# A change to a kernel

A Trainium2 kernel in raw Bass. Each change is traced through the code before it is run; then its result is given, and at the end why.

## The inputs

From the reference program:

~~~python
D_MODEL = 1024
BATCH = 1
SEQ = 512
DEPTH = 1
LRU_WIDTH = D_MODEL // 2
LRU_HEADS = 8
LRU_HEAD_DIM = LRU_WIDTH // LRU_HEADS
CONV_WIDTH = 4
LRU_C = 8.0
POOL_WIDTH = D_MODEL // 2
POOL_WINDOWS = (2, 4, 8, 16)
POOL_GROUPS = len(POOL_WINDOWS)
POOL_GROUP_DIM = POOL_WIDTH // POOL_GROUPS
MIX_WIDTH = LRU_WIDTH + POOL_WIDTH
IN_WIDTH = 2 * LRU_WIDTH + POOL_WIDTH
N_EXPERTS = 32
TOP_K = 4
D_EXPERT = D_MODEL
SWIGLU_LIMIT = 7.0
SWIGLU_ALPHA = 1.702
EXPERT_BLOCK = 256
NORM_EPS = 1e-6
kernel_name = "hybrid_rglru_pool_moe_adaln"
_drawn_inputs = setup_inputs
def setup_inputs(seed: int = 0) -> dict:
    key = jax.random.key(seed)
    ks = jax.random.split(key, 28)
    f32 = jnp.float32
    nrm = lambda k, shape, s: jax.random.normal(k, shape, f32) * s
    gain = lambda k: 1.0 + 0.05 * jax.random.normal(k, (DEPTH, D_MODEL), f32)
    u = jax.random.uniform(ks[13], (DEPTH, LRU_WIDTH), f32, minval=0.9, maxval=0.999)
    p = u ** (1.0 / LRU_C)
    lru_lambda = jnp.log(p) - jnp.log1p(-p)
    return {
        "x": nrm(ks[0], (BATCH, SEQ, D_MODEL), 1.0),
        "c": nrm(ks[1], (BATCH, D_MODEL), 1.0),
        "w_ada": nrm(ks[2], (DEPTH, D_MODEL, 6 * D_MODEL), D_MODEL ** -0.5),
        "b_ada": nrm(ks[3], (DEPTH, 6 * D_MODEL), 0.02),
        "norm_mix_pre": gain(ks[4]),
        "norm_mix_post": gain(ks[5]),
        "w_in": nrm(ks[6], (DEPTH, D_MODEL, IN_WIDTH), D_MODEL ** -0.5),
        "conv_w": nrm(ks[7], (DEPTH, CONV_WIDTH, LRU_WIDTH), CONV_WIDTH ** -0.5),
        "conv_b": nrm(ks[8], (DEPTH, LRU_WIDTH), 0.02),
        "gate_a_w": nrm(ks[9], (DEPTH, LRU_HEADS, LRU_HEAD_DIM, LRU_HEAD_DIM), LRU_HEAD_DIM ** -0.5),
        "gate_a_b": nrm(ks[10], (DEPTH, LRU_WIDTH), 0.02),
        "gate_x_w": nrm(ks[11], (DEPTH, LRU_HEADS, LRU_HEAD_DIM, LRU_HEAD_DIM), LRU_HEAD_DIM ** -0.5),
        "gate_x_b": nrm(ks[12], (DEPTH, LRU_WIDTH), 0.02),
        "lru_lambda": lru_lambda,
        "pool_w": nrm(ks[14], (DEPTH, POOL_GROUPS, POOL_GROUP_DIM, POOL_GROUP_DIM), POOL_GROUP_DIM ** -0.5),
        "pool_b": nrm(ks[15], (DEPTH, POOL_WIDTH), 0.02),
        "pool_scale": 1.0 + 0.05 * jax.random.normal(ks[16], (DEPTH, POOL_WIDTH), f32),
        "w_out": nrm(ks[17], (DEPTH, MIX_WIDTH, D_MODEL), MIX_WIDTH ** -0.5),
        "norm_ffn_pre": gain(ks[18]),
        "norm_ffn_post": gain(ks[19]),
        "router_w": nrm(ks[20], (DEPTH, D_MODEL, N_EXPERTS), D_MODEL ** -0.5),
        "router_b": nrm(ks[21], (DEPTH, N_EXPERTS), 0.01),
        "expert_w1": nrm(ks[22], (DEPTH, N_EXPERTS, D_MODEL, 2 * D_EXPERT), D_MODEL ** -0.5),
        "expert_b1": nrm(ks[23], (DEPTH, N_EXPERTS, 2 * D_EXPERT), 0.02),
        "expert_w2": nrm(ks[24], (DEPTH, N_EXPERTS, D_EXPERT, D_MODEL), D_EXPERT ** -0.5),
        "expert_b2": nrm(ks[25], (DEPTH, N_EXPERTS, D_MODEL), 0.02),
    }
def setup_inputs(seed=0):
    import zlib
    import numpy as np
    out = dict(_drawn_inputs(seed))
    spreads = {}
    factors = {'gate_a_b': 5.559,
     'gate_x_b': 4.89,
     'pool_b': 3.29,
     'router_b': 3.249,
     'expert_b1': 5.988,
     'expert_b2': 8.0}
    for name, (base, spread) in spreads.items():
        noise = np.random.default_rng([zlib.crc32(name.encode()), seed]).standard_normal(out[name].shape)
        drawn = base * np.exp(spread * noise) if base else spread * noise
        out[name] = __import__('jax').numpy.asarray(drawn.astype(out[name].dtype))
    for name, factor in factors.items():
        out[name] = (out[name] * factor).astype(out[name].dtype)
    return out
~~~

## The kernel

This version passes the check below. Parts that the changes do not touch are left out, as marked.

~~~python
import concourse.bass as bass
from concourse import mybir
from contextlib import ExitStack
def hybrid_layer(nc, x, c, w_ada, b_ada, norm_mix_pre, norm_mix_post, w_in, conv_w, conv_b, gate_a_w, gate_a_b,
                 gate_x_w, gate_x_b, lru_lambda, pool_w, pool_b, pool_scale, w_out, norm_ffn_pre, norm_ffn_post,
                 router_w, router_b, expert_w1, expert_b1, expert_w2, expert_b2, out):
    fp32, i32, u32 = mybir.dt.float32, mybir.dt.int32, mybir.dt.uint32
    ALU, ACT, AX = mybir.AluOpType, mybir.ActivationFunctionType, mybir.AxisListType
    P = 128
    T, D = x.shape[1], x.shape[2]
    TT = T // P
    KT = D // P
    E, F2 = expert_w1.shape[1], expert_w1.shape[3]
    F = F2 // 2
    TOPK = 4
    FT = w_in.shape[2] // P // 3
    CONV = conv_w.shape[1]
    LRU_C, EPS, LIMIT, ALPHA = 8.0, 1e-6, 7.0, 1.702
    J = 4
    H = 32
    QW = D // J
    QM = QW // P
    UW = F2 // J
    N2 = 2
    HW = D // N2
    YP = N2 * H
    STEPS_MAX = T * TOPK // (2 * H) + E
    NQ = 2 * STEPS_MAX + 4
    EMPTY = 1 << 20
    PADC, PADP = CONV - 1, 15
    h_rows = nc.dram_tensor("h_rows", (T * J, QW), fp32).ap()
    y_rows = nc.dram_tensor("y_rows", (T * TOPK * N2, HW), fp32).ap()
# ... lines 33 to 40 left out
    with ctx:
        def sb(name, shape, dt=fp32):
            return ctx.enter_context(nc.sbuf_tensor(name, shape, dt))
        def sem(name):
            return ctx.enter_context(nc.semaphore(name))
        def sems(name, n):
            return [sem(f"{name}{i}") for i in range(n)]
        W1 = sb("W1", [P, 2, KT, F2])
        W2 = sb("W2", [P, KT, D])
        OV = sb("OV", [P, 6656])
        x1 = sb("x1", [P, TT, D])
        gate_f_bc = sb("gate_f_bc", [P, D])
        ident = sb("ident", [P, P])
# ... lines 54 to 57 left out
        stat = sb("stat", [P, 8, TT])
        router_bias = sb("router_bias", [P, E])
        def carver(area):
            at = [0]
            def take(*shape):
                n = 1
                for size in shape:
                    n *= size
                v = area[:, at[0]:at[0] + n]
                at[0] += n
                assert at[0] <= area.shape[1], (at[0], area.shape)
                if len(shape) > 1:
                    names = "abcd"[:len(shape)]
                    v = v.rearrange(f"p ({' '.join(names)}) -> p {' '.join(names)}", **dict(zip(names, shape)))
                return v
            return take
        def flat(v):
            return v.rearrange("p a b -> p (a b)")
        HALF = KT // 2
        A_lo, A_hi = flat(W1[:, 0, 0:HALF, :]), flat(W1[:, 0, HALF:KT, :])
        B_lo, B_hi = flat(W1[:, 1, 0:HALF, :]), flat(W1[:, 1, HALF:KT, :])
        ADA_RING, AK = 3, 2
        take = carver(A_lo)
# ... lines 81 to 85 left out
        lru_c = take(8, FT)
        pool_pb = take(FT)
        c_sig = take(KT)
        take = carver(A_hi)
# ... lines 90 to 99 left out
        take = carver(B_lo)
        mixb = take(2, D)
        junk = take(D)
        hn = take(2, D)
        h2T = take(2, KT, P)
        take = carver(B_hi)
        hT = take(KT, T)
# ... lines 107 to 110 left out
        B_HI = B_hi.shape[1]
        router_sb = carver(B_hi[:, B_HI - KT * E:])(KT, E)
        vec_rows = carver(B_hi[:, B_HI - KT * E - P:])(P)
        bc = carver(B_hi[:, KT * T:])(3, D)
        TK = TT * TOPK
        take = carver(B_hi)
        slot_val = take(TK, 2, NQ)
        hot_t = take(TK, P)
        hot_e = take(TT, TOPK, E)
        route_tmp = take(TK, E)
        catT = carver(OV)(KT, T)
        xn = carver(OV)(TT, D)
        take = carver(OV[:, KT * T:])
        ada_rows = take(6, QW)
        gain_rows = take(4, QW)
        take = carver(OV[:, KT * T:])
        iota_q = take(NQ)
        iota_t = take(P)
        iota_e = take(E)
        upper = take(P)
        tok_no = take(2, TK)
        j_off = take(2)
        logits = take(TT, E)
        top = take(TT, 8)
        top_i = take(TT, 8).bitcast(u32)
        sel = take(TT, E)
        slot_e = take(TT, E)
        exp_f = take(4, E)
        exp_i = take(3, E).bitcast(i32)
        tk_f = take(4, TK)
        tk_i = take(3, TK).bitcast(i32)
        top_d = take(TT, TOPK)
        top_e = take(TT, TOPK)
        idx_f = take(2 * NQ)
        idx_e = take(2 * NQ)
        take = carver(OV)
        xg = [take(QW), take(QW)]
        xT = take(2, QM, P)
        b1_bc = take(2, UW)
        b2_and_y1 = take(2, HW)
        b2_bc = b2_and_y1[YP:2 * YP]
# ... lines 152 to 156 left out
        idx = take(2, NQ // 2, 2).bitcast(i32)
# ... lines 158 to 161 left out
        bank = [ctx.enter_context(nc.psum_tensor(f"bank{i}", [P, 512], fp32)) for i in range(8)]
        R = 4
        order = [("xT", k) for k in range(KT)] + [("xa", f) for f in range(FT)] + [("xb", f) for f in range(FT)]
        for f in range(FT):
            order += [("r", f), ("i", f), ("ga", f)]
        order += [("pool", f) for f in range(FT)]
        for i in range(TT):
            order += [("mix", i, 0), ("mix", i, 1)]
            if i >= 1:
                order += [("hT", i - 1, 0), ("hT", i - 1, 1), ("logits", i - 1)]
        order += [("hT", TT - 1, 0), ("hT", TT - 1, 1), ("logits", TT - 1)]
        number = {what: n for n, what in enumerate(order)}
        x_in = sems("x_in", TT)
        vec_in = sem("vec_in")
        ada_in = sems("ada_in", ADA_RING)
        win_in = sems("win_in", 2)
        wout_in = sem("wout_in")
# ... lines 179 to 186 left out
        x_sq = sem("x_sq")
        xn_ok = sem("xn_ok")
        vecT_ok = sem("vecT_ok")
        cols_ok = sem("cols_ok")
        c_sig_ok = sem("c_sig_ok")
        c_ok = sem("c_ok")
        lam_abs_ok = sem("lam_abs_ok")
        lam_exp_ok = sem("lam_exp_ok")
        lru_c_ok = sem("lru_c_ok")
        ada_used = sem("ada_used")
        mod_row = sem("mod_row")
# ... lines 198 to 202 left out
        pool_ok = sem("pool_ok")
# ... lines 204 to 206 left out
        gel_sig = sem("gel_sig")
        gel_ok = sem("gel_ok")
        bc_ps = sem("bc_ps")
        bc_ok = sem("bc_ok")
        x1_ok = sem("x1_ok")
        x1_sq = sem("x1_sq")
        hn_ok = sem("hn_ok")
        h_stored = sems("h_stored", 2)
        route_const = sem("route_const")
# ... lines 216 to 220 left out
        slots_ok = sem("slots_ok")
        table_ok = sem("table_ok")
        idx_ok = sem("idx_ok")
# ... lines 224 to 228 left out
        dve_chain = sem("dve_chain")
# ... lines 230 to 262 left out
        COL = {name: CONV * FT + n * FT for n, name in enumerate(
            ("conv_b", "gate_a_b", "gate_x_b", "lru_lambda", "pool_b", "pool_scale", "c"))}
        c_col = cols[:, COL["c"]:COL["c"] + KT]
        gT_bank = [bank[3], bank[6]]
        GELU = 2.0 * (2.0 / 3.141592653589793) ** 0.5
        def u_parts(hf):
            return u_sb[:, hf, :].rearrange("p (n two) -> p n two", two=2)
        def col(name, f):
            return cols[:, COL[name] + f:COL[name] + f + 1]
        def flat3(v):
            return v.rearrange("p a b c -> p (a b c)")
        block = ctx.enter_context(nc.Block())
        def apart(engine):
            engine.sem_inc(apart_n, 1)
        def linker(engine, chain):
            n = [0]
            def link(instruction):
                n[0] += 1
                instruction.then_inc(chain, 1)
                engine.wait_ge(chain, n[0])
            return link
        def load_w1(sp, e, slot, k):
            sp.dma_start(W1[:, slot, k, :], w1_v[bass.ds(e, 1), :, k, :].rearrange("e p n -> p (e n)"))\
                .then_inc(w1_in[slot][k], 16)
        W2_halves = W2[:, :, :].rearrange("p (a k) n -> p a k n", a=2)
        def load_w2(engine, e, c, experts=w2_v):
            for a in range(2):
                k = a * HALF + 2 * c
                src = experts[bass.ds(e, 1), :, k:k + 2, :].rearrange("e p k n -> p (e k) n")
                engine.dma_start(W2_halves[:, a, 2 * c:2 * c + 2, :], src).then_inc(w2_in[c], 16)
        def load_bias(sp, e, slot):
            for j in range(J):
                sp.dma_start(b1_bc[H * j:H * j + H, slot, :], expert_b1[0, bass.ds(e, 1), UW * j:UW * j + UW]
                             .to_broadcast([H, UW])).then_inc(bias_in[slot], 16)
            for n in range(N2):
                sp.dma_start(b2_bc[H * n:H * n + H, slot, :], expert_b2[0, bass.ds(e, 1), HW * n:HW * n + HW]
                             .to_broadcast([H, HW])).then_inc(bias_in[slot], 16)
        BIAS_INC = (J + N2) * 16
        @block.sync
        def _(sp):
            for i in range(TT):
                sp.dma_start(x1[:, i, :], x[0, i * P:(i + 1) * P, :]).then_inc(x_in[i], 16)
            def load_ada(n):
                v, kk = n // (KT // AK), n % (KT // AK)
                if n >= ADA_RING:
                    sp.wait_ge(ada_used, n - ADA_RING + 1)
                sp.dma_start(ada_ring[:, n % ADA_RING, :, :],
                             w_ada_v[:, kk * AK:(kk + 1) * AK, v * D:(v + 1) * D]).then_inc(ada_in[n % ADA_RING], 16)
            def load_win(part, slot):
                sp.dma_start(win_ring[:, slot, :, :], w_in_v[:, :, part * FT * P:(part + 1) * FT * P])\
                    .then_inc(win_in[slot], 16)
            PIECES = KT // AK
# ... lines 315 to 401 left out
        def _(pool):
            link = linker(pool, pool_chain)
            link(nc.gpsimd.memset(ident[:, :], 0.0))
            nc.gpsimd.affine_select(out=ident[:, :], in_=ident[:, :], compare_op=ALU.not_equal, fill=1.0, base=0,
                                    pattern=[[-1, P]], channel_multiplier=1).then_inc(ident_ok, 1)
            nc.gpsimd.memset(ones[:, :], 1.0).then_inc(ident_ok, 1)
            for j in range(J):
                part = slice(H * j, H * j + H)
                src = b_ada[0:1, :].rearrange("a (v q c) -> a q v c", v=6, q=J)[:, j, :, :]
                pool.dma_start(ada_rows[part, :, :], src.to_broadcast([H, 6, QW])).then_inc(rows_in, 16)
                for g, gain in enumerate((norm_mix_pre, norm_mix_post, norm_ffn_pre, norm_ffn_post)):
                    pool.dma_start(gain_rows[part, g, :], gain[0:1, QW * j:QW * j + QW].to_broadcast([H, QW]))\
# ... lines 414 to 421 left out
            pool.dma_start(router_sb, router_w[0].rearrange("(k p) e -> p k e", p=P)).then_inc(router_in, 16)
            pool.dma_start(router_bias[:, :], router_b[0:1, :].to_broadcast([P, E])).then_inc(router_in, 16)
            nc.gpsimd.memset(xb_pad[:, :, 0:PADP], 0.0).then_inc(pads_ok, 1)
            nc.gpsimd.iota(inv_count, [[1, PADP + 1]], base=1, channel_multiplier=0,
                           allow_small_or_imprecise_dtypes=True).then_inc(window_ok, 1)
            pool.wait_ge(pool_const, 1)
            L = T + PADP
            for g in range(FT):
# ... lines 430 to 439 left out
                link(nc.gpsimd.tensor_tensor(p_out[:, 0:w - 1], cur[:, PADP:PADP + w - 1], inv_count[:, 0:w - 1], ALU.mult))
                nc.gpsimd.tensor_tensor(p_out, p_out, xb, ALU.subtract).then_inc(pool_ok, 1)
                pool.wait_ge(pool_ok, g + 1)
            pool.wait_ge(bc_ps, 4)
            IMP = dict(allow_small_or_imprecise_dtypes=True)
            nc.gpsimd.iota(iota_q, [[1, NQ]], base=0, channel_multiplier=0, **IMP).then_inc(route_const, 1)
            nc.gpsimd.iota(iota_t, [[0, J], [1, H]], base=0, channel_multiplier=0, **IMP).then_inc(route_const, 1)
            nc.gpsimd.iota(iota_e, [[1, E]], base=0, channel_multiplier=0, **IMP).then_inc(route_const, 1)
            nc.gpsimd.iota(tok_no[:, 0, :], [[P, TT], [0, TOPK]], base=1, channel_multiplier=1, **IMP)\
                .then_inc(route_const, 1)
            nc.gpsimd.iota(tok_no[:, 1, :], [[P * TOPK, TT], [1, TOPK]], base=1, channel_multiplier=TOPK, **IMP)\
                .then_inc(route_const, 1)
            link(nc.gpsimd.memset(upper, 1.0))
            nc.gpsimd.affine_select(out=upper, in_=upper, compare_op=ALU.is_gt, fill=0.0, base=0,
                                    pattern=[[1, P]], channel_multiplier=-1).then_inc(route_const, 1)
            for i in range(TT):
                pool.wait_ge(hn_ok, i + 1)
                pool.dma_start(h_store[i * P:(i + 1) * P, :], hn[:, i % 2, :]).then_inc(h_stored[i % 2], 16)
            for s in range(2):
                pool.wait_ge(h_stored[s], 16 * TT // 2)
            pool.wait_ge(idx_ok, 1)
            link(nc.gpsimd.memset(xg[0], 0.0))
            link(nc.gpsimd.memset(xg[1], 0.0))
            def gather(step):
                nc.gpsimd.tensor_copy(src_cur[:, :].rearrange("p (a b) -> p a b", a=1), idx[:, 0, bass.ds(step, 1), :])\
                    .then_inc(src_ok, 1)
                pool.wait_ge(src_ok, step + 1)
                apart(pool)
                for hf in range(2):
                    pool.indirect_dma_start(xg[hf], None, h_rows, bass.IndirectOffsetOnAxis(ap=src_cur[:, hf:hf + 1], axis=0),
                                            bounds_check=T * J - 1, oob_is_err=False).then_inc(xg_in, 16)
            def scatter(hf, n, step):
                pool.wait_ge(y_ok[hf], n + 1)
                nc.gpsimd.tensor_copy(dst_cur[hf][:, :].rearrange("p (a b) -> p a b", a=1),
                                      idx[0:YP, 1, bass.ds(step, 1), hf:hf + 1]).then_inc(dst_ok[hf], 1)
                pool.wait_ge(dst_ok[hf], n + 1)
                apart(pool)
                pool.indirect_dma_start(y_rows, bass.IndirectOffsetOnAxis(ap=dst_cur[hf][:, 0:1], axis=0), y_sb[hf], None,
                                        bounds_check=T * TOPK * N2 - 1, oob_is_err=False).then_inc(y_stored[hf], 16)
            NOTHING = NQ // 2 - 1
            for hf in range(2):
                nc.gpsimd.memset(y_sb[hf], 0.0).then_inc(y_ok[hf], 1)
            scatter(1, 0, NOTHING)
            gather(0)
# ... lines 484 to 489 left out
            def scatter_before():
                s = pool.snap(step, min_val=0, max_val=STEPS_MAX)
                at = pool.snap(before, min_val=0, max_val=NOTHING)
                scatter(0, s, at)
                with pool.If(pool.snap(before_halves, min_val=0, max_val=T // H) > 1):
                    n = pool.snap(full, min_val=0, max_val=STEPS_MAX)
                    at = pool.snap(before, min_val=0, max_val=NOTHING)
                    scatter(1, n + 1, at)
                    pool.reg_add(full, full, 1)
# ... lines 499 to 520 left out
        def _(act):
# ... lines 522 to 524 left out
            for v in (conv_b, gate_a_b, gate_x_b, lru_lambda, pool_b, pool_scale):
                vecs.append((at, v[0].rearrange("(f p) -> f p", p=P)))
                at += FT
            vecs.append((at, c[0].rearrange("(k p) -> k p", p=P)))
            for at, v in vecs:
                act.dma_start(vec_rows[at:at + v.shape[0], :], v).then_inc(vec_in, 16)
            act.wait_ge(cols_ok, 1)
            nc.scalar.activation(c_sig, c_col, ACT.Sigmoid).then_inc(c_sig_ok, 1)
            act.wait_ge(lam_abs_ok, 1)
            nc.scalar.activation(lru_c[:, 1, :], lru_c[:, 0, :], ACT.Exp, scale=-1.0).then_inc(lam_exp_ok, 1)
            for i in range(TT):
                act.wait_ge(x_in[i], 16)
                nc.scalar.activation(hT[:, 2 * i:2 * i + 2, :].rearrange("p a b -> p (a b)"), x1[:, i, :], ACT.Square,
                                     accum_out=stat[:, 0, i:i + 1]).then_inc(x_sq, 1)
            roots = [0]
            def root(v):
                roots[0] += 1
                act.wait_ge(ms_ok, roots[0])
                nc.scalar.activation(v, v, ACT.Sqrt).then_inc(rms_ok, 1)
            for i in range(TT):
                root(stat[:, 1, i:i + 1])
            def take_out(what):
                n = number[what]
                act.wait_ge(prod, n + 1)
                return bank[n % R]
            act.wait_ge(mod_col_ok, 1)
            act.wait_ge(x_sq, TT)
            for k in range(KT):
                ps = take_out(("xT", k))
                nc.scalar.activation(hT[:, k, :], ps[:, :], ACT.Identity, bias=mod_col[:, 0, k // QM, k % QM:k % QM + 1],
                                     scale=mod_col[:, 1, k // QM, k % QM:k % QM + 1]).then_inc(evac, 1)
            for f in range(FT):
                ps = take_out(("xa", f))
                if f >= 2:
                    act.wait_ge(conv_ok, f - 1)
                nc.scalar.activation(xa_pad[:, f % 2, PADC:], ps[:, :], ACT.Copy).then_inc(evac, 1)
            act.wait_ge(pads_ok, 1)
            for f in range(FT):
                ps = take_out(("xb", f))
                if f >= 2:
                    act.wait_ge(pool_ok, f - 1)
                nc.scalar.activation(xb_pad[:, f % 2, PADP:], ps[:, :], ACT.Copy).then_inc(evac, 1)
            act.wait_ge(lru_c_ok, 1)
            for f in range(FT):
                ps = take_out(("r", f))
                if f:
                    act.wait_ge(lru_in, 3 * f)
                nc.scalar.activation(rgate, ps[:, :], ACT.Sigmoid, bias=col("gate_a_b", f)).then_inc(evac, 1)
                ps = take_out(("i", f))
                if f >= 2:
                    act.wait_ge(lru_ok, f - 1)
                nc.scalar.activation(igate[:, f % 2, :], ps[:, :], ACT.Sigmoid, bias=col("gate_x_b", f)).then_inc(evac, 1)
                act.wait_ge(evac, number["i", f] + 1)
                nc.scalar.activation(decay[:, f % 2, :], rgate, ACT.Exp, scale=lru_c[:, 5, f:f + 1]).then_inc(lru_in, 1)
                nc.scalar.activation(decay2[:, f % 2, :], rgate, ACT.Exp, scale=lru_c[:, 6, f:f + 1]).then_inc(lru_in, 1)
                nc.scalar.activation(tanh_m[:, f % 2, :], rgate, ACT.Tanh, scale=lru_c[:, 7, f:f + 1]).then_inc(lru_in, 1)
                act.wait_ge(m2_ok, f + 1)
                nc.scalar.activation(tanh_m[:, f % 2, :], tanh_m[:, f % 2, :], ACT.Sqrt).then_inc(root_ok, 1)
                ps = take_out(("ga", f))
                if f >= 2:
                    act.wait_ge(gel_ok, f - 1)
                nc.scalar.activation(ga[:, f % 2, :], ps[:, :], ACT.Copy).then_inc(evac, 1)
                if f >= 1:
                    act.wait_ge(gel_in, f)
                    nc.scalar.activation(gel, gel, ACT.Sigmoid, scale=GELU).then_inc(gel_sig, 1)
            act.wait_ge(gel_in, FT)
            nc.scalar.activation(gel, gel, ACT.Sigmoid, scale=GELU).then_inc(gel_sig, 1)
            for f in range(FT):
                ps = take_out(("pool", f))
                nc.scalar.activation(catT[:, FT + f, :], ps[:, :], ACT.Identity, bias=pool_pb[:, f:f + 1],
                                     scale=col("pool_scale", f)).then_inc(evac, 1)
            bc_to = [bc[:, 0, :], bc[:, 1, :], bc[:, 2, :], gate_f_bc[:, :]]
            mixes = 0
            for what in order[number["mix", 0, 0]:]:
                ps = take_out(what)
                i = what[1]
                if what[0] == "mix":
                    n = what[2]
                    if i >= 2:
                        act.wait_ge(x1_ok, i - 1)
                    link(nc.scalar.activation(junk[:, 0:512], ps[:, :], ACT.Square, accum_out=stat[:, 2 + n, i:i + 1]))
                    nc.scalar.activation(mixb[:, i % 2, n * 512:(n + 1) * 512], ps[:, :], ACT.Copy).then_inc(evac, 1)
                    if n == 1:
                        if i == 0:
                            for v in range(4):
                                act.wait_ge(bc_ps, v + 1)
                                nc.scalar.activation(bc_to[v][:, 0:512], bank[4][:, :], ACT.Copy).then_inc(bc_ok, 1)
                                nc.scalar.activation(bc_to[v][:, 512:D], bank[5][:, :], ACT.Copy).then_inc(bc_ok, 1)
                        root(stat[:, 4, i:i + 1])
                        act.wait_ge(x1_ok, i + 1)
                        nc.scalar.activation(junk, x1[:, i, :], ACT.Square, accum_out=stat[:, 5, i:i + 1])\
                            .then_inc(x1_sq, 1)
                        act.wait_ge(x1_sq, i + 1)
                        root(stat[:, 6, i:i + 1])
                elif what[0] == "hT":
                    n = what[2]
                    nc.scalar.activation(h2T[:, i % 2, n * HALF:(n + 1) * HALF, :].rearrange("p a b -> p (a b)"), ps[:, :],
                                         ACT.Copy).then_inc(evac, 1)
                else:
                    nc.scalar.activation(logits[:, i, :], ps[:, 0:E], ACT.Copy).then_inc(evac, 1)
            act.wait_ge(top_ok, 1)
            nc.scalar.activation(top_e, top_d, ACT.Exp).then_inc(top_exp, 1)
            act.preload_act_table(ACT.Sigmoid)
            def take_xT(s):
                act.wait_ge(xT_ps, s + 1)
                nc.scalar.activation(flat3(xT), bank[2][:, :], ACT.Copy).then_inc(xT_ok, 1)
            def sigmoid(hf, n):
                act.wait_ge(glu_ok[hf], n + 1)
                nc.scalar.activation(act_g[:, hf, :], u_parts(hf)[:, :, 0], ACT.Sigmoid, scale=ALPHA).then_inc(sig_ok[hf], 1)
            def take_gT(hf, n):
                act.wait_ge(gT_ps[hf], n + 1)
                nc.scalar.activation(flat(gT[:, hf, :, :]), gT_bank[hf][:, 0:QW], ACT.Copy).then_inc(gT_ok[hf], 1)
            take_xT(0)
            act.wait_ge(counts_ok, 4)
# ... lines 639 to 675 left out
            for i in range(TT):
                act.wait_ge(y_in[i], 16)
                nc.scalar.activation(fin[:, i, :], y_all[:, i, 0, :], ACT.Copy, scale=gates[:, i, 0:1]).then_inc(y_first, 1)
            for i in range(TT):
                act.wait_ge(f_sum, i + 1)
                nc.scalar.activation(fin_junk, fin[:, i, :], ACT.Square, accum_out=stat[:, 0, i:i + 1]).then_inc(f_sq, 1)
                act.wait_ge(f_sq, i + 1)
                root(stat[:, 1, i:i + 1])
        @block.vector
        def _(dve):
# ... lines 686 to 688 left out
            rms_n = [0]
            def rstd(dst, src, link=link):
                rms_n[0] += 1
                TS(dst, src, 1.0 / D, EPS, ALU.mult, ALU.add).then_inc(ms_ok, 1)
                dve.wait_ge(rms_ok, rms_n[0])
                link(nc.vector.reciprocal(dst, dst))
            dve.wait_ge(vecT_ok, 1)
            nc.vector.tensor_copy(cols, bank[7][:, 0:48]).then_inc(cols_ok, 1)
            dve.wait_ge(cols_ok, 1)
            lam = cols[:, COL["lru_lambda"]:COL["lru_lambda"] + FT]
            STT(lru_c[:, 0, :], lam, -1.0, lam, ALU.mult, ALU.max).then_inc(lam_abs_ok, 1)
            dve.wait_ge(c_sig_ok, 1)
            link(TTo(c_sig, c_sig, c_col, ALU.mult))
            nc.vector.tensor_copy(c_rep, c_sig.unsqueeze(2).to_broadcast([P, KT, H])).then_inc(c_ok, 1)
            for i in range(TT):
                dve.wait_ge(x_sq, i + 1)
                rstd(stat[:, 1, i:i + 1], stat[:, 0, i:i + 1])
                TS(xn[:, i, :], x1[:, i, :], stat[:, 1, i:i + 1], None, ALU.mult).then_inc(xn_ok, 1)
            dve.wait_ge(lam_exp_ok, 1)
            z, q, q2, p = lru_c[:, 1, :], lru_c[:, 2, :], lru_c[:, 3, :], lru_c[:, 4, :]
            link(TS(q, z, 2.0, None, ALU.add))
            link(nc.vector.reciprocal(q, q))
            link(TTo(q, q, z, ALU.mult))
            link(TTo(q2, q, q, ALU.mult))
# ... lines 713 to 719 left out
            link(TS(lru_c[:, 6, :], p, -2.0 * LRU_C, None, ALU.mult))
            TS(lru_c[:, 7, :], p, LRU_C, None, ALU.mult).then_inc(lru_c_ok, 1)
            link(TTo(pool_pb, cols[:, COL["pool_b"]:COL["pool_b"] + FT], cols[:, COL["pool_scale"]:COL["pool_scale"] + FT],
                     ALU.mult))
            dve.wait_ge(window_ok, 1)
            nc.vector.reciprocal(inv_count, inv_count).then_inc(pool_const, 1)
            def mod_vector(v):
                row = ada_rows[:, v, :]
# ... lines 728 to 731 left out
                if gain is None:
                    add.then_inc(mod_row, 1)
                    return
                link(add)
                g = gain_rows[:, gain, :]
                if v in (1, 4):
                    STT(row, row, 1.0, g, ALU.add, ALU.mult).then_inc(mod_row, 1)
                else:
                    TTo(row, row, g, ALU.mult).then_inc(mod_row, 1)
            mod_vector(0)
            mod_vector(1)
# ... lines 743 to 764 left out
            def gelu_end(f):
                dve.wait_ge(gel_sig, f + 1)
                link(TTo(gel, gel, ga[:, f % 2, :], ALU.mult))
                TTo(catT[:, f, :], catT[:, f, :], gel, ALU.mult).then_inc(gel_ok, 1)
            for f in range(FT):
# ... lines 770 to 783 left out
                if f:
                    dve.wait_ge(gel_ok, f)
                link(TTo(gel, g, g, ALU.mult))
                link(TS(gel, gel, 0.044715, 1.0, ALU.mult, ALU.add))
                TTo(gel, gel, g, ALU.mult).then_inc(gel_in, 1)
            gelu_end(FT - 1)
            for i in range(TT):
                dve.wait_ge(evac, number["mix", i, 1] + 1)
                link(TTo(stat[:, 4, i:i + 1], stat[:, 2, i:i + 1], stat[:, 3, i:i + 1], ALU.add))
                rstd(stat[:, 4, i:i + 1], stat[:, 4, i:i + 1])
                if i == 0:
                    dve.wait_ge(bc_ok, 8)
                m = mixb[:, i % 2, :]
                link(STT(m, m, stat[:, 4, i:i + 1], bc[:, 0, :], ALU.mult, ALU.mult))
                TTo(x1[:, i, :], x1[:, i, :], m, ALU.add).then_inc(x1_ok, 1)
                dve.wait_ge(x1_ok, i + 1)
                dve.wait_ge(x1_sq, i + 1)
                rstd(stat[:, 6, i:i + 1], stat[:, 5, i:i + 1])
                if i >= 2:
                    dve.wait_ge(evac, number["hT", i - 2, 1] + 1)
                    dve.wait_ge(h_stored[i % 2], 16 * (i // 2))
                h = hn[:, i % 2, :]
                link(STT(h, x1[:, i, :], stat[:, 6, i:i + 1], bc[:, 2, :], ALU.mult, ALU.mult))
                TTo(h, h, bc[:, 1, :], ALU.add).then_inc(hn_ok, 1)
            dve.wait_ge(evac, number["logits", TT - 1] + 1)
            dve.wait_ge(router_in, 32)
            dve.wait_ge(route_const, 6)
            dve.wait_ge(hn_ok, TT)
            def over(v, axis, *shape):
                return v.unsqueeze(axis).to_broadcast(list(shape))
            for j in range(J):
                link(nc.vector.memset(j_off[H * j:H * j + H, 0:1], float(j - J)))
                link(nc.vector.memset(j_off[H * j:H * j + H, 1:2], float(j - N2)))
            link(TTo(logits, logits, over(router_bias[:, :], 1, P, TT, E), ALU.add))
            for i in range(TT):
                link(nc.vector.max(top[:, i, :], logits[:, i, :]))
                link(nc.vector.max_index(top_i[:, i, :], top[:, i, :], logits[:, i, :]))
            link(nc.vector.tensor_copy(tk_f[:, 0, :].rearrange("p (i k) -> p i k", i=TT), top_i[:, :, 0:TOPK]))
# ... lines 822 to 825 left out
            TTo(sel, sel, hot_e[:, :, 3, :], ALU.add).then_inc(sel_ok, 1)
            TTo(top_d, top[:, :, 0:TOPK], top[:, :, 0:1].to_broadcast([P, TT, TOPK]), ALU.subtract).then_inc(top_ok, 1)
            dve.wait_ge(top_exp, 1)
            link(nc.vector.reduce_sum(top_d[:, :, 0], top_e, axis=AX.X))
# ... lines 830 to 836 left out
            link(TS(exp_i[:, 0, :], exp_i[:, 1, :], 1, None, ALU.arith_shift_right))
            nc.vector.tensor_copy(counts[0:1, 0, :], exp_i[0:1, 2, :]).then_inc(counts_ok, 1)
            nc.vector.tensor_copy(counts[0:1, 1, :], exp_i[0:1, 1, :]).then_inc(counts_ok, 1)
            nc.vector.tensor_copy(counts[0:1, 2, :], exp_i[0:1, 0, :]).then_inc(counts_ok, 1)
            link(TS(exp_f[:, 0, :], exp_i[:, 2, :], 1.0, 16.0, ALU.min, ALU.mult))
            link(nc.vector.memset(exp_f[:, 0, 0:1], 16.0))
# ... lines 843 to 851 left out
            link(nc.vector.reduce_sum(tk_f[:, 1, :], route_tmp, axis=AX.X))
            link(nc.vector.tensor_copy(tk_i[:, 0, :], tk_f[:, 1, :]))
            link(TS(tk_i[:, 1, :], tk_i[:, 0, :], 5, None, ALU.arith_shift_right))
            link(TS(tk_i[:, 2, :], tk_i[:, 0, :], H - 1, None, ALU.bitwise_and))
            link(nc.vector.tensor_copy(tk_f[:, 2:4, :], tk_i[:, 1:3, :]))
            link(TTo(hot_t, over(iota_t, 1, P, TK, P), over(tk_f[:, 3, :], 2, P, TK, P), ALU.is_equal))
            link(TTo(slot_val[:, :, 0, :], over(iota_q, 1, P, TK, NQ), over(tk_f[:, 2, :], 2, P, TK, NQ), ALU.is_equal))
            link(TTo(slot_val[:, :, 1, :], slot_val[:, :, 0, :], over(tok_no[:, 1, :], 2, P, TK, NQ), ALU.mult))
            TTo(slot_val[:, :, 0, :], slot_val[:, :, 0, :], over(tok_no[:, 0, :], 2, P, TK, NQ), ALU.mult)\
                .then_inc(slots_ok, 1)
            dve.wait_ge(table_ok, 1)
            tab = bank[6][:, 0:2 * NQ]
            link(TS(idx_e, tab, 0.0, float(EMPTY), ALU.is_equal, ALU.mult))
            link(TS(idx_f[:, 0:NQ], tab[:, 0:NQ], float(J), j_off[:, 0:1], ALU.mult, ALU.add))
            link(TS(idx_f[:, NQ:2 * NQ], tab[:, NQ:2 * NQ], float(N2), j_off[:, 1:2], ALU.mult, ALU.add))
            TTo(idx.rearrange("p v s h -> p (v s h)"), idx_f, idx_e, ALU.add).then_inc(idx_ok, 1)
            dve.wait_ge(idx_ok, 1)
            def activate(hf, n, slot, bias_arrived):
                dve.wait_ge(bias_in[slot], bias_arrived)
                dve.wait_ge(u_ps[hf], n + 1)
                gate, lin = u_parts(hf)[:, :, 0], u_parts(hf)[:, :, 1]
                TTo(u_sb[:, hf, :], bank[hf][:, :], b1_bc[:, slot, :], ALU.add).then_inc(u_ok[hf], 1)
                dve.wait_ge(u_ok[hf], n + 1)
                TS(gate, gate, LIMIT, None, ALU.min).then_inc(glu_ok[hf], 1)
                TS(lin, lin, LIMIT, -LIMIT, ALU.min, ALU.max).then_inc(lin_ok[hf], 1)
                dve.wait_ge(lin_ok[hf], n + 1)
                STT(lin, lin, 1.0, gate, ALU.add, ALU.mult).then_inc(mul_ok[hf], 1)
                dve.wait_ge(mul_ok[hf], n + 1)
                dve.wait_ge(sig_ok[hf], n + 1)
                TTo(act_g[:, hf, :], lin, act_g[:, hf, :], ALU.mult).then_inc(act_ok[hf], 1)
            def finish(hf, n, slot):
                dve.wait_ge(y_ps[hf], n + 1)
                TTo(y_part[:, hf, :], bank[4 + hf][YP:2 * YP, :], b2_bc[:, slot, :], ALU.add).then_inc(y_part_ok[hf], 1)
                dve.wait_ge(y_part_ok[hf], n + 1)
                dve.wait_ge(y_stored[hf], 16 * n + 16)
                TTo(y_sb[hf], bank[4 + hf][0:YP, :], y_part[:, hf, :], ALU.add).then_inc(y_ok[hf], 1)
            dve.wait_ge(counts_ok, 4)
            step, full = dve.alloc_register("dve_step"), dve.alloc_register("dve_full")
# ... lines 890 to 933 left out
        def _(pe):
# ... lines 935 to 938 left out
            def ready(what):
                n = number[what]
                if n >= R:
                    pe.wait_ge(evac, n - R + 1)
                return bank[n % R]
# ... lines 944 to 965 left out
            mod(1)
            pe.wait_ge(mod_row, 2)
            for v in range(2):
                for m in range(QM):
# ... lines 970 to 978 left out
            def u_part(name, slot, count):
                pe.wait_ge(win_in[slot], 16 * count)
                for f in range(FT):
                    ps = ready((name, f))
                    for k in range(KT):
                        last = mm(ps[:, :], win_ring[:, slot, k, f * P:(f + 1) * P], hT[:, k, :], start=(k == 0),
                                  stop=(k == KT - 1))
                    last.then_inc(prod, 1)
                    yield f
# ... lines 988 to 993 left out
            for f in range(FT):
                mod(2 + f)
                pe.wait_ge(conv_ok, f + 1)
                for n, name in enumerate(("r", "i")):
                    ps = ready((name, f))
                    mm(ps[:, :], gate_bd[:, n, f, :], conv_x[:, f, :], start=True, stop=True).then_inc(prod, 1)
                next(ga_parts)
            pe.wait_ge(pool_in, 16)
            for g in range(FT):
                pe.wait_ge(pool_ok, g + 1)
                ps = ready(("pool", g))
                mm(ps[:, :], pool_sb[:, g, :], catT[:, FT + g, :], start=True, stop=True).then_inc(prod, 1)
            pe.wait_ge(wout_in, 16)
            pe.wait_ge(gel_ok, FT)
            pe.wait_ge(evac, number["pool", FT - 1] + 1)
            pe.wait_ge(router_in, 32)
            for what in order[number["mix", 0, 0]:]:
                i = what[1]
                if what[0] == "hT":
                    pe.wait_ge(hn_ok, i + 1)
                if what[0] == "logits":
                    pe.wait_ge(evac, number["hT", i, 1] + 1)
                ps = ready(what)
                if what[0] == "mix":
# ... lines 1018 to 1023 left out
                        col_at = (what[2] * HALF + k) * P
                        last = tr(ps[:, k * P:(k + 1) * P], hn[:, i % 2, col_at:col_at + P], ident[:, :])
                else:
                    for k in range(KT):
                        last = mm(ps[:, 0:E], h2T[:, i % 2, k, :], router_sb[:, k, :], start=(k == 0), stop=(k == KT - 1))
                last.then_inc(prod, 1)
                if what == ("mix", 0, 1):
                    pe.wait_ge(mod_row, 6)
                    for v in range(4):
                        if v:
                            pe.wait_ge(bc_ok, 2 * v)
                        for j in range(J):
                            last = mm(bank[4 + j // 2][:, (j % 2) * QW:(j % 2 + 1) * QW], ident[:, H * j:H * j + 1].to_broadcast([P, P]),
                                      ada_rows[:, 2 + v, :], start=True, stop=True)
                        last.then_inc(bc_ps, 1)
            pe.wait_ge(route_const, 6)
            pe.wait_ge(sel_ok, 1)
            pe.wait_ge(bc_ok, 8)
            for i in range(TT):
                for b in range(i + 1):
                    mm(bank[4][:, i * E:(i + 1) * E], upper if b == i else ones[:, :], sel[:, b, :], start=(b == 0),
                       stop=(b == i))
            for i in range(TT):
                last = mm(bank[5][:, 0:E], ones[:, :], sel[:, i, :], start=(i == 0), stop=(i == TT - 1))
            last.then_inc(rank_ok, 1)
            pe.wait_ge(slots_ok, 1)
            for n in range(TK):
                last = mm(bank[6][:, 0:2 * NQ], hot_t[:, n, :], slot_val[:, n, :, :].rearrange("p a b -> p (a b)"),
                          start=(n == 0), stop=(n == TK - 1))
            last.then_inc(table_ok, 1)
            def transpose_x(s, first=False):
                pe.wait_ge(xg_in, 32 * s + 32)
                if not first:
                    pe.wait_ge(xT_ok, s)
                for hf in range(2):
                    for m in range(QM):
                        at = (hf * QM + m) * P
                        last = tr(bank[2][:, at:at + P], xg[hf][:, m * P:(m + 1) * P], ident[:, :])
                last.then_inc(xT_ps, 1)
# ... lines 1063 to 1079 left out
            def transpose_g(hf, n):
                pe.wait_ge(act_ok[hf], n + 1)
                for m in range(QM):
                    last = tr(gT_bank[hf][:, m * P:(m + 1) * P], act_g[:, hf, m * P:(m + 1) * P], ident[:, :])
                last.then_inc(gT_ps[hf], 1)
# ... lines 1085 to 1100 left out
            LAG = 3
# ... lines 1102 to 1153 left out
_INS = ["x", "c", "w_ada", "b_ada", "norm_mix_pre", "norm_mix_post", "w_in", "conv_w", "conv_b", "gate_a_w", "gate_a_b",
        "gate_x_w", "gate_x_b", "lru_lambda", "pool_w", "pool_b", "pool_scale", "w_out", "norm_ffn_pre",
        "norm_ffn_post", "router_w", "router_b", "expert_w1", "expert_b1", "expert_w2", "expert_b2"]
def kernel(**inputs):
# ... lines 1158 to 1163 left out
    for name in _INS:
        a = _np.ascontiguousarray(inputs[name])
        arrays[f"in_{name}"] = a
        args.append(nc.dram_tensor(f"in_{name}", a.shape, _mybir.dt.from_np(a.dtype), kind="ExternalInput").ap())
    out = nc.dram_tensor("out_0", arrays["in_x"].shape, _mybir.dt.float32, kind="ExternalOutput").ap()
# ... lines 1169 to 1172 left out
~~~

## The check

Each version is built for the chip and then run in the instruction-level simulator with its race detector on. The run must end, and the outputs must be finite and agree with the reference within bounds. A version can fail by a data race, a semaphore race, a deadlock, NaN or inf, wrong values, a read of memory that it has not written, or a refusal by the build. The simulator fills memory that was never written with NaN and refuses most reads of bytes that still belong to an earlier tile.

## Change 1, to the kernel above

~~~diff
--- before.py
+++ after.py
@@ -114,7 +114,7 @@
         bc = carver(B_hi[:, KT * T:])(3, D)
         TK = TT * TOPK
         take = carver(B_hi)
-        slot_val = take(TK, 2, NQ)
+        slot_val = take(TK, NQ)
         hot_t = take(TK, P)
         hot_e = take(TT, TOPK, E)
         route_tmp = take(TK, E)
@@ -128,7 +128,7 @@
         iota_t = take(P)
         iota_e = take(E)
         upper = take(P)
-        tok_no = take(2, TK)
+        tok_no = take(TK)
         j_off = take(2)
         logits = take(TT, E)
         top = take(TT, 8)
@@ -141,8 +141,9 @@
         tk_i = take(3, TK).bitcast(i32)
         top_d = take(TT, TOPK)
         top_e = take(TT, TOPK)
-        idx_f = take(2 * NQ)
-        idx_e = take(2 * NQ)
+        idx_f = take(2, NQ)
+        idx_e = take(NQ)
+        idx_n = take(NQ).bitcast(i32)
         take = carver(OV)
         xg = [take(QW), take(QW)]
         xT = take(2, QM, P)
@@ -166,10 +167,13 @@
             order += [("r", f), ("i", f), ("ga", f)]
         order += [("pool", f) for f in range(FT)]
         for i in range(TT):
-            order += [("mix", i, 0), ("mix", i, 1)]
+            order.append(("mix", i, 0))
+            if i >= 2:
+                order.append(("logits", i - 2))
+            order.append(("mix", i, 1))
             if i >= 1:
-                order += [("hT", i - 1, 0), ("hT", i - 1, 1), ("logits", i - 1)]
-        order += [("hT", TT - 1, 0), ("hT", TT - 1, 1), ("logits", TT - 1)]
+                order += [("hT", i - 1, 0), ("hT", i - 1, 1)]
+        order += [("logits", TT - 2), ("hT", TT - 1, 0), ("hT", TT - 1, 1), ("logits", TT - 1)]
         number = {what: n for n, what in enumerate(order)}
         x_in = sems("x_in", TT)
         vec_in = sem("vec_in")
@@ -445,9 +449,7 @@
             nc.gpsimd.iota(iota_q, [[1, NQ]], base=0, channel_multiplier=0, **IMP).then_inc(route_const, 1)
             nc.gpsimd.iota(iota_t, [[0, J], [1, H]], base=0, channel_multiplier=0, **IMP).then_inc(route_const, 1)
             nc.gpsimd.iota(iota_e, [[1, E]], base=0, channel_multiplier=0, **IMP).then_inc(route_const, 1)
-            nc.gpsimd.iota(tok_no[:, 0, :], [[P, TT], [0, TOPK]], base=1, channel_multiplier=1, **IMP)\
-                .then_inc(route_const, 1)
-            nc.gpsimd.iota(tok_no[:, 1, :], [[P * TOPK, TT], [1, TOPK]], base=1, channel_multiplier=TOPK, **IMP)\
+            nc.gpsimd.iota(tok_no, [[P * TOPK, TT], [1, TOPK]], base=1, channel_multiplier=TOPK, **IMP)\
                 .then_inc(route_const, 1)
             link(nc.gpsimd.memset(upper, 1.0))
             nc.gpsimd.affine_select(out=upper, in_=upper, compare_op=ALU.is_gt, fill=0.0, base=0,
@@ -528,10 +530,6 @@
             vecs.append((at, c[0].rearrange("(k p) -> k p", p=P)))
             for at, v in vecs:
                 act.dma_start(vec_rows[at:at + v.shape[0], :], v).then_inc(vec_in, 16)
-            act.wait_ge(cols_ok, 1)
-            nc.scalar.activation(c_sig, c_col, ACT.Sigmoid).then_inc(c_sig_ok, 1)
-            act.wait_ge(lam_abs_ok, 1)
-            nc.scalar.activation(lru_c[:, 1, :], lru_c[:, 0, :], ACT.Exp, scale=-1.0).then_inc(lam_exp_ok, 1)
             for i in range(TT):
                 act.wait_ge(x_in[i], 16)
                 nc.scalar.activation(hT[:, 2 * i:2 * i + 2, :].rearrange("p a b -> p (a b)"), x1[:, i, :], ACT.Square,
@@ -543,6 +541,10 @@
                 nc.scalar.activation(v, v, ACT.Sqrt).then_inc(rms_ok, 1)
             for i in range(TT):
                 root(stat[:, 1, i:i + 1])
+            act.wait_ge(cols_ok, 1)
+            nc.scalar.activation(c_sig, c_col, ACT.Sigmoid).then_inc(c_sig_ok, 1)
+            act.wait_ge(lam_abs_ok, 1)
+            nc.scalar.activation(lru_c[:, 1, :], lru_c[:, 0, :], ACT.Exp, scale=-1.0).then_inc(lam_exp_ok, 1)
             def take_out(what):
                 n = number[what]
                 act.wait_ge(prod, n + 1)
@@ -594,7 +596,18 @@
                 nc.scalar.activation(catT[:, FT + f, :], ps[:, :], ACT.Identity, bias=pool_pb[:, f:f + 1],
                                      scale=col("pool_scale", f)).then_inc(evac, 1)
             bc_to = [bc[:, 0, :], bc[:, 1, :], bc[:, 2, :], gate_f_bc[:, :]]
-            mixes = 0
+            act.wait_ge(gel_ok, FT)
+            act.wait_ge(pool_ok, FT)
+            for v in range(4):
+                act.wait_ge(bc_ps, v + 1)
+                for n in range(2):
+                    nc.scalar.activation(bc_to[v][:, n * 512:(n + 1) * 512], bank[4 + 2 * (v % 2) + n][:, :], ACT.Copy)\
+                        .then_inc(bc_ok, 1)
+            def x1_square(i):
+                act.wait_ge(x1_ok, i + 1)
+                nc.scalar.activation(junk, x1[:, i, :], ACT.Square, accum_out=stat[:, 5, i:i + 1]).then_inc(x1_sq, 1)
+                act.wait_ge(x1_sq, i + 1)
+                root(stat[:, 6, i:i + 1])
             for what in order[number["mix", 0, 0]:]:
                 ps = take_out(what)
                 i = what[1]
@@ -605,21 +618,15 @@
                     link(nc.scalar.activation(junk[:, 0:512], ps[:, :], ACT.Square, accum_out=stat[:, 2 + n, i:i + 1]))
                     nc.scalar.activation(mixb[:, i % 2, n * 512:(n + 1) * 512], ps[:, :], ACT.Copy).then_inc(evac, 1)
                     if n == 1:
+                        root(stat[:, 4, i:i + 1])
                         if i == 0:
-                            for v in range(4):
-                                act.wait_ge(bc_ps, v + 1)
-                                nc.scalar.activation(bc_to[v][:, 0:512], bank[4][:, :], ACT.Copy).then_inc(bc_ok, 1)
-                                nc.scalar.activation(bc_to[v][:, 512:D], bank[5][:, :], ACT.Copy).then_inc(bc_ok, 1)
-                        root(stat[:, 4, i:i + 1])
-                        act.wait_ge(x1_ok, i + 1)
-                        nc.scalar.activation(junk, x1[:, i, :], ACT.Square, accum_out=stat[:, 5, i:i + 1])\
-                            .then_inc(x1_sq, 1)
-                        act.wait_ge(x1_sq, i + 1)
-                        root(stat[:, 6, i:i + 1])
+                            x1_square(i)
                 elif what[0] == "hT":
                     n = what[2]
                     nc.scalar.activation(h2T[:, i % 2, n * HALF:(n + 1) * HALF, :].rearrange("p a b -> p (a b)"), ps[:, :],
                                          ACT.Copy).then_inc(evac, 1)
+                    if n == 1 and i + 1 < TT:
+                        x1_square(i + 1)
                 else:
                     nc.scalar.activation(logits[:, i, :], ps[:, 0:E], ACT.Copy).then_inc(evac, 1)
             act.wait_ge(top_ok, 1)
@@ -692,6 +699,10 @@
                 TS(dst, src, 1.0 / D, EPS, ALU.mult, ALU.add).then_inc(ms_ok, 1)
                 dve.wait_ge(rms_ok, rms_n[0])
                 link(nc.vector.reciprocal(dst, dst))
+            for i in range(TT):
+                dve.wait_ge(x_sq, i + 1)
+                rstd(stat[:, 1, i:i + 1], stat[:, 0, i:i + 1])
+                TS(xn[:, i, :], x1[:, i, :], stat[:, 1, i:i + 1], None, ALU.mult).then_inc(xn_ok, 1)
             dve.wait_ge(vecT_ok, 1)
             nc.vector.tensor_copy(cols, bank[7][:, 0:48]).then_inc(cols_ok, 1)
             dve.wait_ge(cols_ok, 1)
@@ -700,10 +711,6 @@
             dve.wait_ge(c_sig_ok, 1)
             link(TTo(c_sig, c_sig, c_col, ALU.mult))
             nc.vector.tensor_copy(c_rep, c_sig.unsqueeze(2).to_broadcast([P, KT, H])).then_inc(c_ok, 1)
-            for i in range(TT):
-                dve.wait_ge(x_sq, i + 1)
-                rstd(stat[:, 1, i:i + 1], stat[:, 0, i:i + 1])
-                TS(xn[:, i, :], x1[:, i, :], stat[:, 1, i:i + 1], None, ALU.mult).then_inc(xn_ok, 1)
             dve.wait_ge(lam_exp_ok, 1)
             z, q, q2, p = lru_c[:, 1, :], lru_c[:, 2, :], lru_c[:, 3, :], lru_c[:, 4, :]
             link(TS(q, z, 2.0, None, ALU.add))
@@ -807,12 +814,12 @@
                 TTo(h, h, bc[:, 1, :], ALU.add).then_inc(hn_ok, 1)
             dve.wait_ge(evac, number["logits", TT - 1] + 1)
             dve.wait_ge(router_in, 32)
-            dve.wait_ge(route_const, 6)
+            dve.wait_ge(route_const, 5)
             dve.wait_ge(hn_ok, TT)
             def over(v, axis, *shape):
                 return v.unsqueeze(axis).to_broadcast(list(shape))
             for j in range(J):
-                link(nc.vector.memset(j_off[H * j:H * j + H, 0:1], float(j - J)))
+                link(nc.vector.memset(j_off[H * j:H * j + H, 0:1], float(j)))
                 link(nc.vector.memset(j_off[H * j:H * j + H, 1:2], float(j - N2)))
             link(TTo(logits, logits, over(router_bias[:, :], 1, P, TT, E), ALU.add))
             for i in range(TT):
@@ -855,16 +862,16 @@
             link(TS(tk_i[:, 2, :], tk_i[:, 0, :], H - 1, None, ALU.bitwise_and))
             link(nc.vector.tensor_copy(tk_f[:, 2:4, :], tk_i[:, 1:3, :]))
             link(TTo(hot_t, over(iota_t, 1, P, TK, P), over(tk_f[:, 3, :], 2, P, TK, P), ALU.is_equal))
-            link(TTo(slot_val[:, :, 0, :], over(iota_q, 1, P, TK, NQ), over(tk_f[:, 2, :], 2, P, TK, NQ), ALU.is_equal))
-            link(TTo(slot_val[:, :, 1, :], slot_val[:, :, 0, :], over(tok_no[:, 1, :], 2, P, TK, NQ), ALU.mult))
-            TTo(slot_val[:, :, 0, :], slot_val[:, :, 0, :], over(tok_no[:, 0, :], 2, P, TK, NQ), ALU.mult)\
-                .then_inc(slots_ok, 1)
+            link(TTo(slot_val, over(iota_q, 1, P, TK, NQ), over(tk_f[:, 2, :], 2, P, TK, NQ), ALU.is_equal))
+            TTo(slot_val, slot_val, over(tok_no, 2, P, TK, NQ), ALU.mult).then_inc(slots_ok, 1)
             dve.wait_ge(table_ok, 1)
-            tab = bank[6][:, 0:2 * NQ]
+            tab = bank[6][:, 0:NQ]
+            link(TS(idx_n, tab, -1.0, None, ALU.add))
             link(TS(idx_e, tab, 0.0, float(EMPTY), ALU.is_equal, ALU.mult))
-            link(TS(idx_f[:, 0:NQ], tab[:, 0:NQ], float(J), j_off[:, 0:1], ALU.mult, ALU.add))
-            link(TS(idx_f[:, NQ:2 * NQ], tab[:, NQ:2 * NQ], float(N2), j_off[:, 1:2], ALU.mult, ALU.add))
-            TTo(idx.rearrange("p v s h -> p (v s h)"), idx_f, idx_e, ALU.add).then_inc(idx_ok, 1)
+            link(TS(idx_n, idx_n, -TOPK, None, ALU.bitwise_and))
+            link(TS(idx_f[:, 1, :], tab, float(N2), j_off[:, 1:2], ALU.mult, ALU.add))
+            link(TS(idx_f[:, 0, :], idx_n, j_off[:, 0:1], None, ALU.add))
+            TTo(idx.rearrange("p v s h -> p v (s h)"), idx_f, over(idx_e, 1, P, 2, NQ), ALU.add).then_inc(idx_ok, 1)
             dve.wait_ge(idx_ok, 1)
             def activate(hf, n, slot, bias_arrived):
                 dve.wait_ge(bias_in[slot], bias_arrived)
@@ -1003,6 +1010,14 @@
                 pe.wait_ge(pool_ok, g + 1)
                 ps = ready(("pool", g))
                 mm(ps[:, :], pool_sb[:, g, :], catT[:, FT + g, :], start=True, stop=True).then_inc(prod, 1)
+            pe.wait_ge(mod_row, 6)
+            for v in range(4):
+                if v >= 2:
+                    pe.wait_ge(bc_ok, 2 * v - 2)
+                for j in range(J):
+                    last = mm(bank[4 + 2 * (v % 2) + j // 2][:, (j % 2) * QW:(j % 2 + 1) * QW],
+                              ident[:, H * j:H * j + 1].to_broadcast([P, P]), ada_rows[:, 2 + v, :], start=True, stop=True)
+                last.then_inc(bc_ps, 1)
             pe.wait_ge(wout_in, 16)
             pe.wait_ge(gel_ok, FT)
             pe.wait_ge(evac, number["pool", FT - 1] + 1)
@@ -1027,16 +1042,7 @@
                     for k in range(KT):
                         last = mm(ps[:, 0:E], h2T[:, i % 2, k, :], router_sb[:, k, :], start=(k == 0), stop=(k == KT - 1))
                 last.then_inc(prod, 1)
-                if what == ("mix", 0, 1):
-                    pe.wait_ge(mod_row, 6)
-                    for v in range(4):
-                        if v:
-                            pe.wait_ge(bc_ok, 2 * v)
-                        for j in range(J):
-                            last = mm(bank[4 + j // 2][:, (j % 2) * QW:(j % 2 + 1) * QW], ident[:, H * j:H * j + 1].to_broadcast([P, P]),
-                                      ada_rows[:, 2 + v, :], start=True, stop=True)
-                        last.then_inc(bc_ps, 1)
-            pe.wait_ge(route_const, 6)
+            pe.wait_ge(route_const, 5)
             pe.wait_ge(sel_ok, 1)
             pe.wait_ge(bc_ok, 8)
             for i in range(TT):
@@ -1048,8 +1054,7 @@
             last.then_inc(rank_ok, 1)
             pe.wait_ge(slots_ok, 1)
             for n in range(TK):
-                last = mm(bank[6][:, 0:2 * NQ], hot_t[:, n, :], slot_val[:, n, :, :].rearrange("p a b -> p (a b)"),
-                          start=(n == 0), stop=(n == TK - 1))
+                last = mm(bank[6][:, 0:NQ], hot_t[:, n, :], slot_val[:, n, :], start=(n == 0), stop=(n == TK - 1))
             last.then_inc(table_ok, 1)
             def transpose_x(s, first=False):
                 pe.wait_ge(xg_in, 32 * s + 32)
~~~

### Trace

1. The hunks, in order.
- Carvers: `slot_val` becomes (TK, NQ), `tok_no` becomes (TK), `idx_f` becomes (2, NQ), `idx_e` becomes (NQ), and `idx_n` (int32) is new.
- `order`: each `logits` moves later, so `number`, `prod`, `evac` and the R = 4 banks follow.
- Pool: one `tok_no` iota instead of two.
- ACT: the `c_sig` and lambda steps move after the first four roots; the `bc` copies move before the mix loop, on banks 4 to 7; `x1_square(i+1)` moves behind `hT(i,1)`.
- DVE: the `xn` loop moves to the front; `route_const` 5; new index arithmetic.
- PE: the `bc` matmuls move behind the pool matmuls; the table matmul is NQ columns wide.

2. Space. NQ = 2*64+4 = 132 and TK = 16. The route carve loses 16 words in `tok_no`; the index group stays 264+132+132 = 528 words. It ends at 1782 of the 2560 words after KT*T. In `B_hi`, `slot_val` is 2112 words, `hot_t` ends at 4160, `hot_e` at 4672 and `route_tmp` at 5184, below `router_sb` at 7936. Space is not in question.

3. Do those tiles overwrite live data? `bc` spans 4096 to 7168, so `hot_t`, `hot_e` and `route_tmp` lie over `bc[:, 0]` and the start of `bc[:, 1]`. The readers of `bc` are DVE's own mix steps, and `dve.wait_ge(hn_ok, TT)` stands before the first overwrite. The older `hT` bytes were last read by matmuls whose evacuation precedes the mix phase.

4. Front of ACT and DVE: is there a cycle? ACT issues four squares (x_sq 1..4), then root 1 waits for `ms_ok` 1. DVE now begins with `x_sq` 1, increments `ms_ok`, waits `rms_ok` 1 and writes `xn`. Neither needs PE. After root 4 ACT waits `cols_ok`, which DVE gives after `vecT_ok`; DVE then waits `c_sig_ok`, which ACT gives without another root. The chain numbers are handed out in code order, so `dve_chain` stays consistent. The DMAs into `vec_rows` (word 7808 on) do not touch the squares' output in `hT`, words 0 to 4095. No cycle.

5. Moved `bc` matmuls: which banks? v=0 uses banks 4,5; v=1 uses 6,7; v=2 uses 4,5 after `bc_ok` 2; v=3 uses 6,7 after `bc_ok` 4. ACT reads `bank[4 + 2 * (v % 2) + n]` and increments twice per v, so 2 means that banks 4,5 were read and 4 that 6,7 were. Earlier uses: bank 7 was read before `cols_ok`. `mod` and `mod_vector` are partly left out, but `pe.wait_ge(mod_row, 6)` follows all six row results. Banks 0 to 3 belong to `order`. Two starts in one bank clear bits, not data, by the Trainium skill's PSUM page, and nothing accumulates across halves.

6. Does ACT overwrite live bytes with `bc` now that it runs before mix? The layout at lines 107 to 110 is left out. ACT first waits `gel_ok` FT and `pool_ok` FT; those are the last results of DVE's LRU/gelu work and of Pool's windows, and ACT has already evacuated every pool matmul. The removed position had its protection through PE's waits; the new waits name the same producers directly. The copies need those two waits and `bc_ps`, whose matmuls need `mod_row` 6 and not mix, so DVE's `bc_ok` 8 is reachable.

7. Pool starts its iotas at `bc_ps` 4, now earlier. They land on `ada_rows` and `gain_rows`. PE increments `bc_ps` after reading rows 2 to 5, and it waited for the six `mod_row` increments, which follow DVE's gain reads. ACT's `logits` writes are behind its own `bc_ps` 4 wait. The `route_const` increments are iota_q, iota_t, iota_e, tok_no and upper: 5, matching both waits.

8. The order by hand, from m00=0: m00, m01, m10, m11, h00, h01, m20, L0, m21, h10, h11, m30, L1, m31, h20, h21, L2, h30, h31, L3. Every old item appears once. `h2T` slot 0: h00/h01 write, L0 reads, and h20 writes after ACT took L0 out. Slot 1: L1 precedes h30. PE's `logits` waits for `number["hT", i, 1]` evacuated, and L0 comes two items after h01. `hn` slots: DVE at i=2 waits h01 and at i=3 waits h11, plus `h_stored`.

9. Root pairing: ACT does stat4(0), stat6(0) after m01; stat4(1) after m11; stat6(1) after h01; stat4(2) after m21; stat6(2) after h11; stat4(3) after m31; stat6(3) after h21. DVE issues stat4(i), stat6(i) in turn: the same sequence.

10. Deadlock in that loop? h00 needs `hn_ok` 1, which needs x1_sq 1 and stat6(0), both done after m01. At m11 ACT waits for DVE's stat4(1), which comes after hn(0). At h01 ACT waits `x1_ok` 2; DVE can give it because stat4(1) is rooted. Middle trip: hn(2) needs x1_sq 3 (behind h11) and h01's evacuation; m31's root then proceeds. Last: h30 needs hn(3), which needs x1_sq 4 behind h21 and h11's evacuation. Each precedes its waiter. `junk` has one writer engine, with a link or `x1_sq` wait after every use.

11. Index values. `tok_no` = 512*i + 4*p + k + 1, that is 4*token + k + 1. One-hot products sum to that value or 0. `idx_n` = value-1, masked with -4 gives 4*token; adding j gives the row in `h_rows`, since J = TOPK = 4. Empty: -1 & -4 = -4, plus j plus 2^20 stays above the bound 2047. The scatter column keeps 2*value + j - 2. Largest value 2048 is exact in fp32.

12. Operand legality. The mask has int32 in and out with an immediate, the form of `H - 1, None, ALU.bitwise_and`; the negative immediate is new. The skill's page on scalar operands says a bitwise immediate is a raw 32-bit pattern, for which -4 is 0xFFFFFFFC; how the builder encodes a negative int is not shown. The conversion to int32, the mask and the add of the fp32 `j_off` column are each linked. `idx` receives [P,2,132] from `idx_f` and a broadcast `idx_e`, shapes equal. The exact place of `idx` is partly left out, but the index span moves by only 16 words.

13. PE's table matmul writes `bank[6][:, 0:NQ]`, 132 columns, read as `tab`. Bank 6 had v=3's data, drained before `pe.wait_ge(bc_ok, 8)`. All tab columns are written on all 128 partitions.

14. Weighing: no fault follows from the printed lines. The riskiest access is ACT's early write of `bc` over the LRU and pool scratch, closed by `act.wait_ge(gel_ok, FT)` and `act.wait_ge(pool_ok, FT)`. Remaining doubt lies with the negative mask and SP's unseen waits. The forecast is a pass.

Verdict before the run: it passes the check (chance of passing: 85 in 100).

### Result

The version passed the check.

## Why change 1 passed

A near version failed with a data race:

~~~text
RaceCondition: Single-core race (core 0)
WRITE(W1) without proper synchronization with prior op READ(W1) which is DVE instruction #101, but this WRITE is only synchronized with DVE instructions through #100.
Prior Instruction I-1672 : DVE TensorTensor wait:S[gel_sig]>=4 out=[dt.float32@W1_set+31804:[[32768, 128], [1, 512]]] in=[dt.float32@W1_set+31804:[[32768, 128], [1, 512]], dt.float32@W1_set+31292:[[32768, 128], [1, 512]]] op=AluOpType.mult  update:S[dve_chain]++1
Current Instruction I-1114 : ACT Activation out=[dt.float32@W1_set+31232:[[32768, 128], [1, 512]]] in=[dt.float32@bank5_set:[[512, 128], [1, 512]], 0, 1, 0] func=ActivationFunctionType.Copy  update:S[bc_ok]++1
~~~

From that version to this one:

~~~diff
--- before.py
+++ after.py
@@ -597,4 +597,6 @@
                                      scale=col("pool_scale", f)).then_inc(evac, 1)
             bc_to = [bc[:, 0, :], bc[:, 1, :], bc[:, 2, :], gate_f_bc[:, :]]
+            act.wait_ge(gel_ok, FT)
+            act.wait_ge(pool_ok, FT)
             for v in range(4):
                 act.wait_ge(bc_ps, v + 1)
~~~

The place most likely to break is ACT's early copy of the broadcast rows into `bc`. Before change 1 those copies followed the first mix evacuations, so PE's `pe.wait_ge(gel_ok, FT)` stood between DVE's gelu work and them. With the move alone, without the two added waits, they would follow only the pool evacuations and `bc_ps`.

The near version lacks the two added waits. Its message names the pair. I-1672 is the first multiply of `gelu_end(FT - 1)`: it waits `gel_sig` 4 and reads words 31292 to 31803 of `W1`, which by the operands is `ga[:, 1, :]`. I-1114 writes 31232 to 31743 from bank 5, the second half of `bc[:, 2, :]`. They share 452 words. ACT was ordered only through DVE #100, likely by `act.wait_ge(gel_in, FT)`.

In this version `act.wait_ge(gel_ok, FT)` covers it: the fourth `gel_ok` increment sits on the `catT` multiply, issued after the linked `ga` multiply completed. `act.wait_ge(pool_ok, FT)` looks redundant for order: PE waits `pool_ok` before each pool matmul and ACT has evacuated them all (its removal alone is not run).

The deciding rule, from the message and the code: a write over reused bytes that another engine read last needs a wait that covers that last reader.

On a chip. No chip run of this version is shown, and a pass in the simulator leaves that open.

The trace in hindsight. Step 6 decided it, naming `gel_ok` FT as the wait that closes the early `bc` write. It rested on the left-out layout; the near version's message supplies the overlap.

Step 7 is false in "They land on `ada_rows` and `gain_rows`". Pool's five tables fill words 0 to 435 of that carve (132+128+32+128+16), which is rows 0 and 1 of `ada_rows`; `gain_rows` starts at 1536. PE's rows 2 to 5 are therefore not the ones they overwrite.

Step 1 is false in "each `logits` moves later". Only L0 and L1 move, each one place behind the next `mix` item; L2 still follows h21 directly and L3 is still last, as the list in step 8 shows.

Steps 5 and 12 leaned on left-out lines, the banks of `mod` and the place of `idx`. The pass settles in the simulator the doubts over the negative mask and the unseen waits.

When a write into reused scratch is moved ahead of a step whose waits ordered it, find the last reader of each overlaid buffer and check that the moved write now waits on an increment that covers that reader, such as one on the reader itself, on a later compute instruction of its engine, or on an instruction of another engine that had waited for it; a wait on the reader's predecessor, as with `gel_in` here, is not enough.
